# A change to a kernel

A Trainium2 kernel in raw Bass. Each change is traced through the code before it is run; then its result is given, and at the end why.

## The inputs

From the reference program:

~~~python
D_MODEL = 1024
BATCH = 1
SEQ = 256
DEPTH = 2
CHUNK = 64
N_EVEN = (DEPTH + 1) // 2
N_ODD = DEPTH // 2
EPS = 1e-6
NEG_INF = -1e30
HEAD_DIM = 64
A_HEADS = 8
A_KV_HEADS = 2
A_GROUP = A_HEADS // A_KV_HEADS
A_WINDOW = 128
A_WIN_CHUNKS = A_WINDOW // CHUNK
B_HEADS = 8
B_LEFT_CHUNKS = 8
B_MAX_REL = 256
A_Q_W = A_HEADS * HEAD_DIM
A_KV_W = A_KV_HEADS * HEAD_DIM
B_W = B_HEADS * HEAD_DIM
IN_W = A_Q_W + 2 * A_KV_W + 3 * B_W
IN_SPLITS = [A_Q_W, A_Q_W + A_KV_W, A_Q_W + 2 * A_KV_W, A_Q_W + 2 * A_KV_W + B_W, A_Q_W + 2 * A_KV_W + 2 * B_W]
MIX_W = A_Q_W + B_W
C_HEADS = 16
C_Q_LORA = 384
C_KV_LORA = 256
C_NOPE = 64
C_ROPE = 32
C_QK = C_NOPE + C_ROPE
C_V = 64
ROPE_THETA = 10000.0
Q_BLOCK = 128
D_FF = 2816
N_EXPERTS = 8
TOP_K = 2
EXPERT_FF = 3584
kernel_name = "hybrid_chunk_causal_swa_u2_mla_moe"
~~~

The reference program's inputs, by name, type and shape:

~~~text
x: float32 [1, 256, 1024]
ev_attn_norm: float32 [1, 1024]
ev_w_in: float32 [1, 1024, 2304]
ev_a_q_norm: float32 [1, 64]
ev_a_k_norm: float32 [1, 64]
ev_a_sinks: float32 [1, 8]
ev_b_q_norm: float32 [1, 64]
ev_b_k_norm: float32 [1, 64]
ev_b_rel_bias: float32 [1, 8, 513]
ev_w_out: float32 [1, 1024, 1024]
ev_ffn_norm: float32 [1, 1024]
ev_w_gate: float32 [1, 1024, 2816]
ev_w_up: float32 [1, 1024, 2816]
ev_w_down: float32 [1, 2816, 1024]
od_attn_norm: float32 [1, 1024]
od_w_dq: float32 [1, 1024, 384]
od_q_a_norm: float32 [1, 384]
od_w_uq: float32 [1, 384, 1536]
od_w_dkv: float32 [1, 1024, 288]
od_kv_a_norm: float32 [1, 256]
od_w_ukv: float32 [1, 256, 2048]
od_q_norm: float32 [1, 96]
od_k_norm: float32 [1, 96]
od_w_o: float32 [1, 1024, 1024]
od_ffn_norm: float32 [1, 1024]
od_router: float32 [1, 1024, 8]
od_e_gate: float32 [1, 8, 1024, 3584]
od_e_up: float32 [1, 8, 1024, 3584]
od_e_down: float32 [1, 8, 3584, 1024]
~~~

## The kernel

This version passes the check below. Parts that the changes do not touch are left out, as marked.

~~~python
from contextlib import ExitStack
import numpy as np
import concourse.bass as bass
from concourse import mybir
ALU = mybir.AluOpType
ACT = mybir.ActivationFunctionType
AX = mybir.AxisListType
F32 = mybir.dt.float32
F32R = mybir.dt.float32r
I32 = mybir.dt.int32
U32 = mybir.dt.uint32
P = 128
D = 1024
KD = D // P
SEQ = 256
TB = SEQ // P
# ... lines 17 to 20 left out
HD = 64
A_HEADS, A_KV, B_HEADS = 8, 2, 8
# ... lines 23 to 28 left out
N_EXP = 8
E_FF = 3584
CAP = 128
CAP_N = 64
OVER = 4
PAIRS = N_EXP // 2
SLOTS = 2 * (PAIRS + OVER)
OVER_AT = SLOTS + 1
NW = 512
RING = 7
PIECE = KD * NW
SPLITS = 4
QUARTER = PIECE // 4
# ... lines 42 to 49 left out
E_RING = 8
E_PIECE = RING * PIECE // E_RING
# ... lines 52 to 55 left out
HALVED_AT, CUT_AT = E_RING + 3, E_RING + 4
CUT = 2048
E_PIECES = 3 * E_KIND
O_RAW = 5 * E_PIECE
# ... lines 60 to 72 stand in the diff
N_TURN_AFTER = {6: 2, 10: 3}
N_T_BANK = (0, 2)
N_D_BANK = 6
PLAIN = 1
WIDES = 3
LAST_SLOT = SLOTS - 1
SLOT_RANKS = (7, 3, 0, 4, 1, 5, 2, 6)
NOBODY = 4.0 * SEQ
# ... lines 81 to 98 left out
C_ID, C_TRI, C_IOTA, C_DIST, C_MASK, C_ROT = 0, 128, 256, 384, 768, 1152
# ... lines 100 to 102 left out
G_FWD = {0: 0, 1: KD, 2: 2 * KD, 3: 3 * KD}
# ... lines 104 to 106 left out
G_AK, G_BQ, G_BK, G_CQ, G_CK = (G_AQ + i for i in range(1, 6))
# ... lines 108 to 125 left out
    for b, at, keys in ((0, 0, P), (1, P, 2 * P)):
# ... lines 127 to 141 left out
def plan(w):
    pieces, quarters = [], []
    def add(stage, src, nk, n, place, kind="", c=0):
        per = 2 if n <= NW else 1
        first = len(quarters)
        for k in ROW_ORDER.get((stage, c), range(0, nk, per)):
            quarters.append((len(pieces), k, min(per, nk - k)))
        pieces.append(dict(stage=stage, src=src, nk=nk, n=n, place=place, kind=kind, c=c, per=per,
                           q0=first, q1=len(quarters)))
# ... lines 151 to 156 left out
    place = 3
# ... lines 158 to 175 left out
        at = [first + i for i, (c, _) in enumerate(O_ORDER) if c == j]
# ... lines 177 to 210 left out
def trunk(nc, a, out):
# ... lines 212 to 224 left out
    with ExitStack() as ctx:
        def sb(name, shape, dt=F32):
            return ctx.enter_context(nc.sbuf_tensor(name, shape, dt))
        def sem(name):
            return ctx.enter_context(nc.semaphore(name))
        ring = sb("ring", [P, RING, PIECE])
        beside = sb("beside", [P, E_PIECE])
        with nc.sbuf_tensor("w_plain", [P, 2, SPLITS * QUARTER], F32) as w_plain:
# ... lines 233 to 240 stand in the diff
        hT_hi = sb("hT_hi", [P, KD, SEQ], F32R)
        hT_lo = sb("hT_lo", [P, KD, SEQ], F32R)
        with nc.sbuf_tensor("aT_plain", [P, 2 * 5 * SEQ], F32) as aT_plain:
# ... lines 244 to 252 stand in the diff
        gq = sb("gq", [P, C_QK])
        gk = sb("gk", [P, C_QK])
        sinks = sb("sinks", [P, A_HEADS])
        sinks_neg = sb("sinks_neg", [P, A_HEADS])
# ... lines 257 to 267 left out
        NORM = 66
        scratch = ring[:, 5:7, :].rearrange("p a b -> p (a b)")
        proj = scratch[:, 0:TB * IN_W].rearrange("p (t n) -> p t n", t=TB)
        ring_flat = ring[:, :, :].rearrange("p a b -> p (a b)")
# ... lines 272 to 278 stand in the diff
        kbuf = [part.rearrange("p (t n) -> p t n", t=TB)
                for part in (ring_flat[:, O_RAW + O_SLOTS * QUARTER:O_RAW + O_SLOTS * QUARTER + k_size],
# ... lines 281 to 317 left out
        bank = [ctx.enter_context(nc.psum_tensor(f"bank{i}", [P, NW], F32)) for i in range(8)]
        arrived = [sem(f"arrived{i}") for i in range(RING)]
        o_arrived = [sem(f"o_arrived{i}") for i in range(O_SLOTS)]
        e_arrived = [sem(f"e_arrived{i}") for i in range(E_RING)]
# ... lines 322 to 351 left out
        x_added = sem("x_added")
# ... lines 353 to 435 left out
        def in_copy(i, t):
            n = lin[i]["n"]
            dst, src = dest["in"](t, i, n), bank[4 + 2 * (i % 2) + t][:, 0:n]
            if i == 0:
                dst = dst.rearrange("p (g two d) -> p two g d", two=2, d=HD)
# ... lines 441 to 475 left out
        gate_t = sb("gate_t", [P, TB, SLOTS + 1])
        cnt = sb("cnt", [P, 8, N_EXP])
        ids_f = sb("ids_f", [P, SLOTS + 2])
        ids = sb("ids", [1, SLOTS + 2], I32)
# ... lines 480 to 490 stand in the diff
        e_lo_at = [w_lo[:, p, :].rearrange("p (a n) -> p a n", a=8) for p in range(SPLITS)]
# ... lines 492 to 504 stand in the diff
        spread = ones[:, :].rearrange("p (t j e) -> p t j e", t=TB, j=N_EXP)
        out_halves = out[0].rearrange("s (b d) -> (s b) d", b=2)
        router = cst[:, C_DIST:C_DIST + KD * N_EXP]
        router_gained = cst[:, C_DIST + KD * N_EXP:C_DIST + 2 * KD * N_EXP]
# ... lines 509 to 531 left out
        n_used = sem("n_used")
        n_silu = sem("n_silu")
        n_block = sem("n_block")
        n_hidden = sem("n_hidden")
        n_turned = sem("n_turned")
# ... lines 537 to 545 stand in the diff
        scattered = sem("scattered")
        FACTOR = {"in": (NORM, rinv_ready, 1), "dq": (NORM, rinv_ready, 3), "dkv": (NORM, rinv_ready, 3),
# ... lines 548 to 551 left out
        X_ADDS = {0: 0, 1: 4, 2: 8, 3: 12}
# ... lines 553 to 560 left out
        def upto(s, each, more):
            loop, fixed = s
            return each * fixed + more if loop is None else loop * each + (each * fixed + more)
        FIRST = (None, -1)
        def opening(s):
            return s[0] is None and s[1] == FIRST[1]
        def starts(s):
            return s[0] is None and s[1] == 0
        def per_step(s, even, more, unit=1):
            return upto(s, 2 * unit, unit * (more + (1 if even else 2)))
# ... lines 571 to 591 left out
        def _(sp):
# ... lines 593 to 619 left out
            for n, p in enumerate(pieces):
# ... lines 621 to 641 left out
                dst = ring[:, p["place"], 0:p["nk"] * p["n"]].rearrange("p (k n) -> p k n", k=p["nk"])
                sp.dma_start(dst, p["src"]).then_inc(arrived[p["place"]], 16)
# ... lines 644 to 662 left out
            sp.wait_ge(lo_ready, split_under(O_RAW // E_PIECE))
# ... lines 664 to 680 left out
            sp.wait_ge(quarter_used, NQ)
            for m in range(1, HALVED_AT - E_RING):
# ... lines 683 to 690 stand in the diff
                sp.wait_ge(n_used, m + 1)
                load(0, 2 * E_RING + m, e_ring(2 * E_RING + m), e_arrived[m])
            for i in (*range(E_RING + BESIDE, 2 * E_RING), *range(2 * E_RING + BESIDE, E_PIECES)):
                sp.wait_ge(n_used, i - E_RING + 1)
                load(0, i, e_ring(i), e_arrived[i % E_RING])
            def load_tail(e):
                i, ends = E_PIECES - 1, (0, E_PIECE - 2 * D, E_PIECE - D, E_PIECE)
                for m, signal in enumerate((e_arrived[i % E_RING], *tail_arrived)):
                    load(e, i, e_ring(i)[:, ends[m]:ends[m + 1]], signal, slice(ends[m], ends[m + 1]))
            def load_narrow(s, final=False):
# ... lines 701 to 706 stand in the diff
                        sp.wait_ge(lo_ready, upto(s, EQ, split_of_piece(E_PIECES - E_RING + i) - EQ))
                    if final and i == E_PIECES - 1:
# ... lines 709 to 711 left out
            def load_wide(s):
                e = sp.value_load(ids[0:1, bass.ds(upto(s, 2, 2), 1)], min_val=0, max_val=N_EXP - 1)
                for i in range(E_PIECES):
                    if i < E_RING:
                        sp.wait_ge(n_used, upto(s, E_PIECES, 2 * E_PIECES - E_RING + i + 1))
                    else:
                        sp.wait_ge(lo_ready, upto(s, EQ, split_of_piece(i - E_RING)))
                    load(e, i, e_ring(i), e_arrived[i % E_RING], narrow=False)
            sp.wait_ge(route_ready, 1)
            over = sp.value_load(ids[0:1, OVER_AT:OVER_AT + 1], min_val=0, max_val=OVER)
# ... lines 722 to 732 left out
            sp.wait_ge(x_stored, 16)
# ... lines 734 to 740 left out
        def experts_pe(pe, three, turn_norm):
# ... lines 742 to 745 left out
            def turn_late(t):
                pe.wait_ge(hT_hi_ready, 3 * KD + 2)
                pe.wait_ge(x_added, X_ADDS[3] - TB + t + 1)
# ... lines 749 to 791 left out
            def place(b=7):
                for t in range(TB):
                    mm = pe.matmul(bank[b][:, 0:3], oh[:, t, 0:CAP], pick_t[:, t, :], start=(t == 0), stop=(t == 1))
                mm.then_inc(placed, 1)
# ... lines 796 to 811 left out
            def quarter(s, n):
                pe.wait_ge(lo_ready, upto(s, EQ, NQ + n + 1))
# ... lines 814 to 823 left out
            def wide(s):
                def turn(g):
                    ends = ((4 * g + 3) // CHUNK_K + 1) * CHUNK_K * P
                    pe.wait_ge(e_hidden, upto(s, E_UNITS, -(-ends // NW)))
                    for b in range(4):
                        chunk, r = divmod(4 * g + b, CHUNK_K)
                        at = chunk * CHUNK_K * P
                        mm = pe.transpose(bank[T_BANK[g % 2]][:, b * P:(b + 1) * P],
                                          ye_act[:, at + r:at + CHUNK_K * P:CHUNK_K], ident)
                    mm.then_inc(e_turned, 1)
                up0 = E_KIND * E_UNITS // 2
                down0 = 2 * up0
# ... lines 836 to 843 stand in the diff
                        pe.wait_ge(e_silu, upto(s, E_UNITS, min(2 * (n - up0) + 1, E_UNITS - 1)))
                    if n == down0 - 2:
                        pe.wait_ge(e_silu, upto(s, E_UNITS, E_UNITS))
                        turn(0)
                    if n == down0:
                        pe.wait_ge(e_hidden, upto(s, E_UNITS, max(U_BANK.index(b) for b in D_BANK) + 1))
                    if n >= down0 and (n - down0) % 4 == 0:
                        pe.wait_ge(e_aT_lo, upto(s, 7, (n - down0) // 4 + 1))
                    quarter(s, n)
# ... lines 853 to 860 stand in the diff
                even = not opening(s)
                nth = after_next(s)
                def turn(g):
                    pe.wait_ge(n_hidden, upto(nth, 4, 2 if g == 0 else 4))
# ... lines 865 to 876 left out
                def runs(i, at, n):
                    if is_beside(s, i) and i == CUT_AT and at < CUT - HALF < at + n:
                        return (at, CUT - HALF - at), (CUT - HALF, at + n - (CUT - HALF))
                    return ((at, n),)
                def here(i):
                    if is_beside(s, i):
# ... lines 883 to 888 stand in the diff
                    pe.wait_ge(n_rows, upto(nth, 1, 1))
                for i in range(2 * E_KIND):
                    up, k = divmod(i, E_KIND)
                    here(i)
                    if i == E_KIND // 2 and opening(s):
                        pe.wait_ge(n_rows, 1)
# ... lines 895 to 901 stand in the diff
                            return halved[g][:, at:at + n]
                        if is_beside(s, i) and i == CUT_AT:
                            col = g * HALF + at
                            return cut[0][:, col:col + n] if col < CUT else cut[1][:, col - CUT:col - CUT + n]
# ... lines 906 to 908 left out
                    for b, (at, n) in enumerate(N_BLOCKS):
# ... lines 910 to 912 left out
                        if k == KD - 1 and b < 3:
                            mm.then_inc(n_block, 1)
                    mm.then_inc(n_used, 1)
# ... lines 916 to 926 stand in the diff
                pe.wait_ge(n_hidden, upto(nth, 4, 3))
                turn(1)
                for k in range(2 * HALF_K):
# ... lines 930 to 934 left out
                    if k in N_TILES_AT:
                        pe.wait_ge(n_actT_ready, upto(nth, 4, N_TILES_AT[k] + 1))
# ... lines 937 to 941 left out
                    if any((E_UNITS * (j + 1) - 1) // 2 == k for j in range(E_KIND)):
                        mm.then_inc(n_used, 1)
# ... lines 944 to 956 left out
            over = pe.value_load(ids[0:1, OVER_AT:OVER_AT + 1], min_val=0, max_val=OVER)
# ... lines 958 to 964 left out
        def _(pe):
# ... lines 966 to 1064 left out
            def out_quarter(q):
# ... lines 1066 to 1071 left out
                hi, lo = (aT_hi, aT_lo) if k < 4 else (hT_hi, hT_lo)
# ... lines 1073 to 1183 left out
            def ffn():
# ... lines 1185 to 1194 left out
                for n in stage_pieces("ffn"):
# ... lines 1196 to 1206 left out
                    for q in range(p["q0"], p["q1"]):
                        if p["kind"] == "down":
                            hi, lo = hidden_at(c)
# ... lines 1210 to 1251 left out
        def experts_act(act, link):
            for m in range(2):
                act.wait_ge(hT_turned, 4 * 3 + m + 1)
                act.activation(xT(0, slice(2 * m, 2 * m + 2), slice(0, SEQ)),
                               bank[2 + m][:, :].rearrange("p (a n) -> p a n", a=2), ACT.Copy).then_inc(hT_hi_ready, 1)
            act.activation(rt[:, 0:1], eps[:, 0:1], ACT.Sqrt)
            def half_squares(half, col):
                act.wait_ge(x_added, X_ADDS[3] - TB + TB * half)
# ... lines 1260 to 1269 left out
            act.activation(xT(1, slice(0, KD // 2), slice(0, P)), bank[2][:, :].rearrange("p (a n) -> p a n", a=4),
                           ACT.Copy).then_inc(hT_hi_ready, 1)
# ... lines 1272 to 1282 left out
            for t in range(TB):
                o = act.activation(route[:, 13, t:t + 1], route[:, 12, t:t + 1], ACT.Exp,
                                   scale=rinv[:, NORM + t:NORM + t + 1])
# ... lines 1286 to 1293 left out
            for m in range(2):
                act.wait_ge(rows_turned, m + 1)
                act.activation(n_rowsT[:, :, m * CAP_N:(m + 1) * CAP_N],
# ... lines 1297 to 1303 stand in the diff
            def split(s, n):
                i = piece_at(n)
                if new_piece(n):
# ... lines 1307 to 1316 stand in the diff
                    act.activation(eT_hi[:, g % 2 * NW:(g % 2 + 1) * NW], bank[T_BANK[g % 2]][:, :], ACT.Copy)\
                       .then_inc(e_aT_hi, 1)
                down0 = E_KIND * E_UNITS
                for n in range(EQ):
                    if n + AHEAD < EQ:
                        split(s, n + AHEAD)
# ... lines 1323 to 1329 stand in the diff
                    if n == down0 - 2:
                        turned(0)
                    if n >= down0 and (n - down0) % 4 == 1 and n + 4 < EQ:
                        turned((n - down0) // 4 + 1)
                    if n == 73:
# ... lines 1335 to 1352 stand in the diff
                    else:
                        act.wait_ge(n_used, upto(nth, E_PIECES, E_KIND))
                    act.activation(n_act[:, at:at + n], bank[b][:, 0:n], ACT.Silu, scale=rinv_cur).then_inc(n_silu, 1)
                for g, (first, tiles) in enumerate(N_TURNS):
                    act.wait_ge(n_turned, upto(nth, 4, g + 1))
                    act.activation(n_actT[:, first * P:(first + tiles) * P], bank[N_T_BANK[g % 2]][:, 0:tiles * P],
                                   ACT.Copy).then_inc(n_actT_ready, 1)
                if after == "wide":
                    take_gathered(per_step(s, True, 2, 2) - 1, ROW_BANKS)
                    for n in range(2):
                        split(s, n)
                elif after == "narrow":
# ... lines 1365 to 1377 stand in the diff
                wide((None, pair))
            act.wait_ge(route_ready, 1)
            over = act.value_load(ids[0:1, OVER_AT:OVER_AT + 1], min_val=0, max_val=OVER)
# ... lines 1381 to 1387 left out
        def _(act):
            step = [0]
            def link(ins):
                step[0] += 1
                ins.then_inc(act_step, 1)
                act.wait_ge(act_step, step[0])
            split = [0]
            def split_to(q1):
                while split[0] < min(q1, NQ):
# ... lines 1397 to 1403 left out
                    elif n == 1:
                        act.wait_ge(arrived[p["place"]], 16)
                    elif p["stage"] == "o":
                        act.wait_ge(o_arrived[(q - first_o) % O_SLOTS], 16 * ((q - first_o) // O_SLOTS + 1))
                    elif k0 == 0:
                        act.wait_ge(arrived[p["place"]], 16 * (p["turn"] + 1))
# ... lines 1410 to 1415 left out
            def square_sums(n):
# ... lines 1417 to 1425 left out
                act.activation(rt[:, NORM:NORM + TB], ss[:, NORM:NORM + TB], ACT.Sqrt, bias=eps[:, 0:1],
                               scale=1.0 / D).then_inc(norm_sqrt, 1)
            def norm(n):
# ... lines 1429 to 1433 left out
                for k in range(KD):
# ... lines 1435 to 1442 left out
                    act.activation(hT_hi[:, k, :], bank[k // 2][:, (k % 2) * SEQ:(k % 2 + 1) * SEQ], ACT.Copy,
                                   scale=g_cols[:, G_FWD[n] + k:G_FWD[n] + k + 1]).then_inc(hT_hi_ready, 1)
# ... lines 1445 to 1448 left out
            def projection(stage, then=None):
                for i, c in stage_lin(stage):
# ... lines 1451 to 1453 left out
                    if not c["add"]:
                        act.wait_ge(quarter_used, p["q1"])
                        scale = 1.0
                        if stage in FACTOR:
                            col, ready, n = FACTOR[stage]
                            act.wait_ge(ready, n)
                            scale = rinv[:, col:col + 1]
# ... lines 1461 to 1464 left out
            def in_evict(i):
                act.wait_ge(quarter_used, pieces[i]["q1"])
                act.wait_ge(rinv_ready, 1)
                dst, src = in_copy(i, 0)
# ... lines 1469 to 1488 left out
            def heads0():
                act.wait_ge(rows_loaded, 48)
                for i in range(STEPS0):
                    for u in (0, 1) if i == 0 else ():
# ... lines 1493 to 1495 left out
                        if turns_k(u):
                            o = act.activation(kT_of(u), src[:, SEQ:2 * SEQ], ACT.Copy,
                                               scale=g_cols[:, G_AK:G_AK + 1])
                        o.then_inc(qkT_ready, 2)
                    n = i - 2
                    if 0 <= n < HEADS0:
# ... lines 1502 to 1504 left out
                        flat = slope(g) if g < A_HEADS else 1.0
# ... lines 1506 to 1516 left out
                    if i in TURN_STEP:
# ... lines 1518 to 1522 left out
                        else:
                            act.activation(qT0[:, u % 2, :], bank[0][:, 0:SEQ], ACT.Copy,
                                           scale=g_cols[:, G_BQ:G_BQ + 1])
                            act.activation(kT_of(u), bank[0][:, SEQ:2 * SEQ], ACT.Copy,
                                           scale=g_cols[:, G_BK:G_BK + 1]).then_inc(qkT_ready, 2)
# ... lines 1528 to 1658 left out
            for i, c in stage_lin("uq"):
# ... lines 1660 to 1669 left out
                for c0, c1 in zip(cuts, cuts[1:]):
                    o = act.activation(qc(0, c0, c1), bank[4 + 2 * (i % 2)][:, c0 - cuts[0]:c1 - cuts[0]], ACT.Copy,
                                       scale=rinv[:, 2:3])
# ... lines 1673 to 1681 left out
            def key_value_out(j):
                i, c = stage_lin("ukv")[j]
                act.wait_ge(quarter_used, first_ukv + j + 1)
                for t in range(TB if j > 1 else 1):
                    act.activation(kv(t, j * NW, (j + 1) * NW), bank[4 + 2 * (i % 2) + t][:, :], ACT.Copy,
                                   scale=rinv[:, 64 + t:65 + t]).then_inc(copied_act, 1)
# ... lines 1688 to 1726 left out
        def experts_dve(dve, projection, split_to, link):
# ... lines 1728 to 1743 left out
            dve.tensor_copy(xT(1, slice(2, 4), slice(P, SEQ)), late_half(1)).then_inc(hT_lo_ready, 1)
# ... lines 1745 to 1748 left out
            wide = lambda v: v.unsqueeze(2).to_broadcast([P, TB, N_EXP])
# ... lines 1750 to 1770 left out
            iota = cst[:, C_IOTA:C_IOTA + CAP]
# ... lines 1772 to 1784 left out
            dve.wait_ge(counted, 2)
            link(dve.tensor_copy(cnt[:, 0, :], bank[4][:, SEQ:SEQ + 8]))
# ... lines 1787 to 1798 stand in the diff
                    dve.tensor_tensor(hT_lo[:, 4 * m:4 * m + 4, 0:CAP],
                                      bank[banks[m]][:, :].rearrange("p (a n) -> p a n", a=4),
                                      hT_hi[:, 4 * m:4 * m + 4, 0:CAP].bitcast(F32), ALU.subtract).then_inc(e_lo, 1)
# ... lines 1802 to 1813 left out
            def split(s, n):
                dve.wait_ge(hi_ready, upto(s, EQ, NQ + n + 1))
                dve.tensor_tensor(e_lo_at[place_of(n)], eights(e_quarter(n)), e_hi_at[place_of(n)].bitcast(F32),
                                  ALU.subtract).then_inc(lo_ready, 1)
            def next_cur(s, narrow, last=False):
# ... lines 1819 to 1821 left out
                dve.wait_ge(cur_ready, per_step(s, narrow, 1))
# ... lines 1823 to 1829 stand in the diff
                                          iota[:, 0:CAP_N].unsqueeze(1).to_broadcast([P, 2, CAP_N]),
                                          cur[:, t:t + 1], None, ALU.is_equal)
# ... lines 1832 to 1836 left out
            def wide(s, final=False):
                def turned(g):
                    dve.wait_ge(e_aT_hi, upto(s, 7, g + 1))
                    at = slice(g % 2 * NW, (g % 2 + 1) * NW)
                    dve.tensor_tensor(eT_lo[:, at], bank[T_BANK[g % 2]][:, :], eT_hi[:, at].bitcast(F32), ALU.subtract)\
                       .then_inc(e_aT_lo, 1)
                down0 = E_KIND * E_UNITS
                for n in range(EQ):
                    ended = ended_banks("up", n)
                    if n + AHEAD < EQ and not ended:
                        split(s, n + AHEAD)
                    if ended:
                        dve.wait_ge(quarter_used, upto(s, EQ, NQ + n + 1))
                        dve.wait_ge(e_silu, upto(s, E_UNITS, ended[-1] + 1))
                    for b in ended:
                        at = slice(b * NW, (b + 1) * NW)
                        dve.scalar_tensor_tensor(ye_act[:, at], bank[U_BANK[b]][:, :], rinv_cur, ye_act[:, at], ALU.mult,
                                                 ALU.mult).then_inc(e_hidden, 1)
                    if n == down0 - 2:
                        turned(0)
                    if n + AHEAD < EQ and ended:
                        split(s, n + AHEAD)
                    if n == 18:
                        next_cur(s, False, final)
# ... lines 1861 to 1869 stand in the diff
                if opening(s):
                    dve.wait_ge(sorted_ready, 1)
                elif s[0] is not None:
                    dve.wait_ge(spare_ready, 1)
                if after == "wide":
# ... lines 1875 to 1887 stand in the diff
                    else:
                        dve.wait_ge(n_used, upto(nth, E_PIECES, 2 * E_KIND))
# ... lines 1890 to 1901 stand in the diff
                wide((None, pair))
            dve.wait_ge(route_ready, 1)
            over = dve.value_load(ids[0:1, OVER_AT:OVER_AT + 1], min_val=0, max_val=OVER)
# ... lines 1905 to 1911 left out
        def _(dve):
# ... lines 1913 to 1917 left out
            def link(ins):
                step[0] += 1
                ins.then_inc(dve_step, 1)
                dve.wait_ge(dve_step, step[0])
            split = [0]
            def split_to(q1):
                while split[0] < min(q1, NQ):
# ... lines 1925 to 1929 left out
                    dve.tensor_tensor(w_lo[:, q % SPLITS, 0:m], raw_quarter(q),
                                      w_hi[:, q % SPLITS, 0:m].bitcast(F32), ALU.subtract).then_inc(lo_ready, 1)
# ... lines 1932 to 1979 left out
            def in_evict(i):
                dve.wait_ge(quarter_used, pieces[i]["q1"])
                dst, src = in_copy(i, 1)
# ... lines 1983 to 2282 left out
        def _(pool):
# ... lines 2284 to 2287 left out
            def link(ins):
                step[0] += 1
                ins.then_inc(pool_step, 1)
                pool.wait_ge(pool_step, step[0])
# ... lines 2292 to 2345 left out
            pool.dma_start(acf[:, 0:D], a["od_ffn_norm"].to_broadcast([P, D])).then_inc(gain_row_loaded, 16)
            pool.wait_ge(gain_row_loaded, 16)
            for t in range(TB):
# ... lines 2349 to 2355 stand in the diff
            pool.memset(gate_t[:, :, N_EXP:], 0.0)
            pool.memset(pos_t[:, :, N_EXP:], -1.0)
# ... lines 2358 to 2371 left out
            def by_slot(dst, src, nt):
# ... lines 2373 to 2378 left out
                link(pool.tensor_tensor(v[:, :, :, 0:2], v[:, :, :, 0:2], v[:, :, :, 2:4], ALU.add))
                return pool.tensor_tensor(dst.unsqueeze(3), v[:, :, :, 0:1], v[:, :, :, 1:2], ALU.add)
# ... lines 2381 to 2392 stand in the diff
                link(pool.memset(cnt[:, 2, :], 0.0))
                for e in range(1, N_EXP):
                    link(pool.tensor_tensor(cnt[:, 2, e:e + 1], cnt[:, 2, e - 1:e], cnt[:, 1, e - 1:e], ALU.add))
                at = 2 * WIDES + 1
                pool.tensor_copy(pos_t[:, :, LAST_SLOT], pos_t[:, :, at])
                pool.tensor_copy(gate_t[:, :, LAST_SLOT], gate_t[:, :, at])
                link(pool.tensor_copy(ids_f[:, LAST_SLOT:LAST_SLOT + 1], ids_f[:, at:at + 1]))
                for o in range(OVER):
                    slot = 2 * WIDES + 1 + 2 * o
                    link(pool.tensor_scalar(cnt[:, 3, :], cnt[:, 2, :], float(o), None, ALU.is_equal))
                    link(pool.tensor_tensor(cnt[:, 3, :], cnt[:, 3, :], cnt[:, 1, :], ALU.mult))
                    pick = cnt[:, 3, :].unsqueeze(1).to_broadcast([P, TB, N_EXP])
                    link(pool.tensor_tensor(R(9), R(1), pick, ALU.mult))
                    link(row_sum(pos_t[:, :, slot], R(9), R(3)))
                    link(pool.tensor_scalar(pos_t[:, :, slot], pos_t[:, :, slot], -1.0, None, ALU.add))
                    pool.tensor_copy(pos_t[:, :, slot + 1], pos_t[:, :, slot])
                    pool.tensor_scalar(pos_t[:, :, slot], pos_t[:, :, slot], -float(CAP), None, ALU.add)
                    link(pool.tensor_tensor(R(9), R(6), pick, ALU.mult))
                    link(row_sum(gate_t[:, :, slot], R(9), R(3)))
                    pool.tensor_copy(gate_t[:, :, slot + 1], gate_t[:, :, slot])
                    link(pool.tensor_tensor(cnt[:, 3, :], cnt[:, 3, :], cst[:, C_IOTA:C_IOTA + N_EXP], ALU.mult))
# ... lines 2414 to 2451 stand in the diff
        "od_e_gate", "od_e_up", "od_e_down"]
def kernel(**inputs):
# ... lines 2454 to 2467 left out
~~~

## The check

Each version is built for the chip and then run in the instruction-level simulator with its race detector on. The run must end, and the outputs must be finite and agree with the reference within bounds. A version can fail by a data race, a semaphore race, a deadlock, NaN or inf, wrong values, a read of memory that it has not written, or a refusal by the build. The simulator fills memory that was never written with NaN and refuses most reads of bytes that still belong to an earlier tile.

## Change 1, to the kernel above

~~~diff
--- before.py
+++ after.py
@@ -60,13 +60,16 @@
 E_UNITS = E_PIECE // NW
 HALF_K = 14
 CHUNK_K = HALF_K // 2
-G_BANK = (4, 5, 0, 1, 2, 3, 6)
-U_BANK = (7, 4, 5, 0, 1, 2, 3)
+G_BANK = (4, 5, 0, 1, 2, 3, 7)
+U_BANK = (6, 4, 5, 0, 1, 2, 3)
 D_BANK = (4, 5)
 T_BANK = (6, 7)
 ROW_BANKS = (1, 3)
 N_FIRST_BANKS = (7, 6)
 N_PLACE_BANK = 1
+W_PLACE_BANK = 6
+S_BANK = (4, 5, 6, 7)
+STORE_AT = 14
 N_BLOCKS = ((0, 512), (512, 512), (1024, 512), (1536, 256))
 N_TURNS = ((0, 4), (4, 3), (7, 4), (11, 3))
 N_TILES_AT = {0: 0, 4: 1, 14: 2, 18: 3}
@@ -233,8 +236,13 @@
             pass
         w_hi = sb("w_hi", [P, SPLITS, QUARTER], F32R)
         w_lo = sb("w_lo", [P, SPLITS, QUARTER], F32R)
-        flat = sb("flat", [P, 2 * TB * D])
-        xres = flat[:, 0:TB * D].rearrange("p (t d) -> p t d", t=TB)
+        xres = sb("xres", [P, TB, D])
+        with nc.sbuf_tensor("upper", [P, TB * D], F32) as upper:
+            pass
+        with nc.sbuf_tensor("cut_plain", [P, E_PIECE - CUT], F32) as cut_plain:
+            pass
+        flat_r = sb("flat_r", [P, E_PIECE - CUT], F32R)
+        rowsT = sb("rowsT", [P, TB * D - (E_PIECE - CUT)])
         h = sb("h", [P, TB, D])
         with nc.sbuf_tensor("hT_plain", [P, 2 * KD * SEQ], F32) as hT_plain:
             pass
@@ -244,9 +252,9 @@
             pass
         aT_hi = sb("aT_hi", [P, 5, SEQ], F32R)
         aT_lo = sb("aT_lo", [P, 5, SEQ], F32R)
-        gs = flat[:, TB * D:TB * D + TB * NW].rearrange("p (t n) -> p t n", t=TB)
+        gs = upper[:, 0:TB * NW].rearrange("p (t n) -> p t n", t=TB)
         act_t = sb("act_t", [P, TB, NW])
-        y = flat[:, TB * D + TB * NW:]
+        y = upper[:, TB * NW:]
         cst = sb("cst", [P, C_ALL])
         ones = sb("ones", [P, P])
         g_cols = sb("g_cols", [P, G_ALL])
@@ -272,7 +280,7 @@
         o_raw = [ring_flat[:, O_RAW + m * QUARTER:O_RAW + (m + 1) * QUARTER] for m in range(O_SLOTS)]
         head_half = [ring_flat[:, (E_RING - 2 + m) * E_PIECE:(E_RING - 1 + m) * E_PIECE] for m in range(2)]
         hf = h[:, :, :].rearrange("p t n -> p (t n)")
-        gsf = flat[:, TB * D:TB * D + TB * NW]
+        gsf = upper[:, 0:TB * NW]
         g_rows = gsf[0:G_ALL, 0:P]
         acf = act_t[:, :, :].rearrange("p t n -> p (t n)")
         k_size = TB * C_QK
@@ -480,11 +488,11 @@
         cur = sb("cur", [P, TB])
         pick_t = sb("pick_t", [P, TB, 3])
         idx_t = sb("idx_t", [P, 3], U32)
-        idx_next, idx_cur, zero_u = (idx_t[:, i:i + 1] for i in range(3))
-        gates = sb("gates", [P, 7])
-        lower = gates[:, 6:7]
-        next_pair, cur_pair = gates[:, 0:2], gates[:, 2:4]
-        gate_cur, rinv_cur, seen_rows, seen_y = (gates[:, i:i + 1] for i in range(2, 6))
+        idx_last = idx_t[:, 0:1]
+        gates = sb("gates", [P, 8])
+        lower, seen_y = gates[:, 6:7], gates[:, 7:8]
+        next_three, cur_three = gates[:, 0:3], gates[:, 3:6]
+        tok_next, tok_cur, gate_cur, rinv_cur = (gates[:, i:i + 1] for i in (0, 3, 4, 5))
         oh = act_t
         e_hi_at = [w_hi[:, p, :].rearrange("p (a n) -> p a n", a=8) for p in range(SPLITS)]
         e_hi_at += [hT_hi[:, :, CAP:2 * CAP]]
@@ -492,13 +500,17 @@
         e_lo_at += [hT_lo[:, :, CAP:2 * CAP]]
         eT_hi = aT_hi[:, :, :].rearrange("p a n -> p (a n)")
         eT_lo = aT_lo[:, :, :].rearrange("p a n -> p (a n)")
-        ye = beside[:, 0:D]
-        ye_act = flat[:, 0:E_FF]
-        n_act = flat[:, 0:E_FF // 2]
-        n_actT = flat[:, E_FF // 2:E_FF]
-        n_rowsT = flat[:, E_FF:E_FF + NW].rearrange("p (a n) -> p a n", a=4)
+        y_last = cut_plain[:, 0:NW]
+        yn_hi, yn_lo = flat_r[:, 0:NW], flat_r[:, NW:2 * NW]
+        hot_n = flat_r[:, 2 * NW:2 * NW + SEQ]
+        hot_w = flat_r[:, 2 * NW + SEQ:2 * NW + 2 * SEQ]
+        yw_hi, yw_lo = w_hi[:, 0, :], w_lo[:, 0, :]
+        ye_act = beside[:, :]
+        n_act = beside[:, 0:E_FF // 2]
+        n_actT = beside[:, E_FF // 2:E_FF]
+        n_rowsT = rowsT[:, :].rearrange("p (a n) -> p a n", a=4)
         halved = [aT_plain[:, 0:HALVED], hT_plain[:, 0:E_PIECE - HALVED]]
-        cut = [hT_plain[:, KD * SEQ:KD * SEQ + CUT], flat[:, CUT:E_PIECE]]
+        cut = [hT_plain[:, KD * SEQ:KD * SEQ + CUT], cut_plain[:, :]]
         besides = [beside[:, :]] + [w_plain[:, m, 0:E_PIECE] for m in range(2)]
         key, rank, narrow_by = (cnt[:, i, :] for i in (4, 5, 6))
         higher = kr[:, :, :].rearrange("p t n -> p (t n)").rearrange("p (e f) -> p e f", e=N_EXP)
@@ -537,9 +549,11 @@
         n_actT_ready = sem("n_actT_ready")
         sorted_ready = sem("sorted_ready")
         x_stored = sem("x_stored")
+        y_lo_ready = sem("y_lo_ready")
+        spread_done = sem("spread_done")
+        results_added = sem("results_added")
         placed = sem("placed")
         idx_ready = sem("idx_ready")
-        idx_taken = sem("idx_taken")
         gate_taken = sem("gate_taken")
         rows_turned = sem("rows_turned")
         y_ready = sem("y_ready")
@@ -683,8 +697,6 @@
                 load(0, E_RING + m, besides[m], beside_arrived[m])
             load(0, HALVED_AT, halved[1], beside_arrived[HALVED_AT - E_RING], slice(HALVED, E_PIECE))
             load(0, CUT_AT, cut[0], beside_arrived[CUT_AT - E_RING], slice(0, CUT))
-            sp.wait_ge(x_added, X_ADDS[3])
-            sp.dma_start(out[0].rearrange("(t p) d -> p t d", p=P), xres[:, :, :]).then_inc(x_stored, 16)
             sp.wait_ge(logits_done, 1)
             load(0, CUT_AT, cut[1], beside_arrived[CUT_AT - E_RING], slice(CUT, E_PIECE))
             for m in range(BESIDE):
@@ -701,6 +713,9 @@
                 at = slice(LAST_SLOT, LAST_SLOT + 1) if final else bass.ds(upto(s, 2, 1), 1)
                 e = sp.value_load(ids[0:1, at], min_val=0, max_val=N_EXP - 1)
                 for i in range(E_PIECES):
+                    if final and i == STORE_AT:
+                        sp.wait_ge(results_added, upto(s, 1, 1))
+                        sp.dma_start(out[0].rearrange("(t p) d -> p t d", p=P), xres[:, :, :]).then_inc(x_stored, 16)
                     if i >= E_RING or starts(s):
                         sp.wait_ge(n_used, upto(s, E_PIECES, E_PIECES - E_RING + i + 1))
                     else:
@@ -836,8 +851,6 @@
                 for n in range(EQ):
                     if n in (0, 2):
                         pe.wait_ge(e_lo, upto(s, 2, n // 2 + 1))
-                    if n == 3:
-                        pe.wait_ge(gate_taken, per_step(s, False, 1))
                     if n == up0:
                         pe.wait_ge(idx_ready, per_step(s, False, 2))
                     if up0 <= n < up0 + 4:
@@ -853,8 +866,9 @@
                     if n >= down0 and (n - down0) % 4 == 1 and n + 4 < EQ:
                         turn((n - down0) // 4 + 1)
                     if n == 24:
+                        pe.wait_ge(y_lo_ready, per_step(s, False, 0))
                         pe.wait_ge(slot_ready, per_step(s, False, 2))
-                        place()
+                        place(W_PLACE_BANK)
                     if n == 72:
                         slot_half_rows(bank[0])
             def narrow(s, after="wide"):
@@ -883,6 +897,21 @@
                         pe.wait_ge(beside_arrived[i - E_RING], 32 if i in (HALVED_AT, CUT_AT) else 16)
                     else:
                         pe.wait_ge(e_arrived[i % E_RING], narrow_arrived(s, even, i))
+                def spread():
+                    parts = [lambda t, g: (hot_n[g * CAP_N:(g + 1) * CAP_N, t * P:(t + 1) * P],
+                                           [part[g * CAP_N:(g + 1) * CAP_N, :] for part in (yn_hi, yn_lo)])]
+                    if not starts(s):
+                        parts.insert(0, lambda t, g: (hot_w[:, t * P:(t + 1) * P],
+                                                      [part[:, g * NW:(g + 1) * NW] for part in (yw_hi, yw_lo)]))
+                    pe.wait_ge(y_lo_ready, per_step(s, True, 0))
+                    for t in range(TB):
+                        for n, part in enumerate(parts):
+                            for m in range(2):
+                                for g in range(2):
+                                    hot, ys = part(t, g)
+                                    mm = pe.matmul(bank[S_BANK[2 * t + g]][:, :], hot, ys[m], start=(n == m == 0),
+                                                   stop=(n == len(parts) - 1 and m == 1))
+                    mm.then_inc(spread_done, 1)
                 if opening(s):
                     pe.wait_ge(first_rows_half, 1)
                 else:
@@ -895,7 +924,7 @@
                     if i == E_KIND and opening(s):
                         pe.wait_ge(idx_ready, 1)
                     elif i == E_KIND:
-                        pe.wait_ge(y_ready, per_step(s, even, 0))
+                        pe.wait_ge(results_added, upto(s, 1, 1))
                         pe.wait_ge(idx_ready, per_step(s, even, 1 if after == "nothing" else 2))
                     def weights(g, at, n):
                         if is_beside(s, i) and i == HALVED_AT:
@@ -916,11 +945,14 @@
                     if i == 2 and opening(s):
                         pe.wait_ge(slot_ready, 1)
                         place()
+                    elif i == 2:
+                        spread()
                     if i == 13 and opening(s):
                         pe.wait_ge(n_silu, 4)
                         pe.wait_ge(slot_ready, 2)
                         place(N_PLACE_BANK)
                     if i == 5 and after == "wide":
+                        pe.wait_ge(results_added, upto(s, 1, 1))
                         pe.wait_ge(slot_ready, per_step(s, True, 2))
                         place()
                 turn(0)
@@ -1297,7 +1329,7 @@
                                bank[N_FIRST_BANKS[m]][:, 0:4 * CAP_N].rearrange("p (a n) -> p a n", a=4), ACT.Copy)\
                    .then_inc(first_rows_half if m == 0 else n_rows, 1)
             act.wait_ge(idx_ready, 1)
-            act.activation(cur_pair, next_pair, ACT.Copy).then_inc(gate_taken, 1)
+            act.activation(cur_three, next_three, ACT.Copy).then_inc(gate_taken, 1)
             def take_half_rows(turned, src):
                 act.wait_ge(rows_turned, turned)
                 act.activation(n_rowsT, src[:, :].rearrange("p (a n) -> p a n", a=4), ACT.Copy).then_inc(n_rows, 1)
@@ -1307,10 +1339,10 @@
                     act.wait_ge(e_arrived[i % E_RING], wide_arrived(s, i))
                 act.wait_ge(quarter_used, upto(s, EQ, NQ + same_place_before(n) + 1))
                 act.activation(e_hi_at[place_of(n)], eights(e_quarter(n)), ACT.Copy).then_inc(hi_ready, 1)
-            def next_pair_taken(s, narrow):
-                act.wait_ge(y_ready, per_step(s, narrow, 1))
+            def next_taken(s, narrow):
+                act.wait_ge(y_lo_ready, per_step(s, narrow, 1))
                 act.wait_ge(idx_ready, per_step(s, narrow, 2))
-                act.activation(cur_pair, next_pair, ACT.Copy).then_inc(gate_taken, 1)
+                act.activation(cur_three, next_three, ACT.Copy).then_inc(gate_taken, 1)
             def wide(s):
                 def turned(g):
                     act.wait_ge(e_turned, upto(s, 7, g + 1))
@@ -1323,7 +1355,6 @@
                     ended = ended_banks("gate", n)
                     if ended:
                         act.wait_ge(quarter_used, upto(s, EQ, NQ + n + 1))
-                        act.wait_ge(x_stored, 16)
                     for b in ended:
                         act.activation(ye_act[:, b * NW:(b + 1) * NW], bank[G_BANK[b]][:, :], ACT.Silu, scale=rinv_cur)\
                            .then_inc(e_silu, 1)
@@ -1335,18 +1366,17 @@
                         take_half_rows(per_step(s, False, 2, 2), bank[0])
                 act.wait_ge(quarter_used, upto(s, EQ, NQ + EQ))
                 act.wait_ge(gate_taken, per_step(s, False, 1))
-                act.wait_ge(idx_taken, per_step(s, False, 1))
                 for half in range(2):
-                    o = act.activation(ye[:, half * NW:(half + 1) * NW], bank[D_BANK[half]][:, :], ACT.Copy,
+                    o = act.activation(yw_hi[:, half * NW:(half + 1) * NW], bank[D_BANK[half]][:, :], ACT.Copy,
                                        scale=gate_cur)
                 o.then_inc(y_ready, 1)
-                next_pair_taken(s, False)
+                next_taken(s, False)
             def narrow(s, after="wide"):
                 even = not opening(s)
                 nth = after_next(s)
                 act.wait_ge(gate_taken, per_step(s, even, 1))
                 if opening(s):
-                    act.wait_ge(x_stored, 16)
+                    act.wait_ge(n_used, E_RING + 1)
                 for b, (at, n) in enumerate(N_BLOCKS):
                     if b < 3:
                         act.wait_ge(n_block, upto(nth, 6, b + 1))
@@ -1365,13 +1395,13 @@
                     take_half_rows(per_step(s, even, 2, 2), bank[ROW_BANKS[0]])
                 act.wait_ge(n_used, upto(nth, E_PIECES, E_PIECES))
                 act.wait_ge(gate_taken, per_step(s, even, 1))
-                act.wait_ge(idx_taken, per_step(s, even, 1))
-                act.activation(ye[:, 0:NW], bank[N_D_BANK][:, :], ACT.Copy, scale=gate_cur).then_inc(y_ready, 1)
-                if after != "nothing":
-                    next_pair_taken(s, even)
+                result = y_last if after == "nothing" else yn_hi
+                act.activation(result, bank[N_D_BANK][:, :], ACT.Copy, scale=gate_cur).then_inc(y_ready, 1)
                 if after == "wide":
                     for n in range(2, AHEAD):
                         split(s, n)
+                if after != "nothing":
+                    next_taken(s, even)
             narrow(FIRST, "narrow")
             for pair in range(PLAIN):
                 narrow((None, pair))
@@ -1787,12 +1817,27 @@
             dve.wait_ge(e_once, 1)
             link(dve.tensor_scalar(route[:, 15, 0:TB], route[:, 13, 0:TB], 1.0, None, ALU.add))
             dve.reciprocal(route[:, 15, 0:TB], route[:, 15, 0:TB]).then_inc(weighed, 1)
-            def take_placed(b=7):
-                dve.tensor_scalar(idx_next, bank[b][:, 0:1], NOBODY, None, ALU.add)
-                dve.tensor_copy(next_pair, bank[b][:, 1:3]).then_inc(idx_ready, 1)
-            def take_halves_placed(b=7):
-                dve.tensor_scalar(idx_next, bank[b][:, 0:1], 2.0, lower, ALU.mult, ALU.add)
-                dve.tensor_copy(next_pair, bank[b][:, 1:3]).then_inc(idx_ready, 1)
+            def take_placed(b=7, last=False):
+                if last:
+                    dve.tensor_scalar(idx_last, bank[b][:, 0:1], 2.0, lower, ALU.mult, ALU.add)
+                dve.tensor_copy(next_three, bank[b][:, 0:3]).then_inc(idx_ready, 1)
+            def turn_hot(dst, tok):
+                for t in range(TB):
+                    dve.tensor_scalar(dst[:, t * P:(t + 1) * P], iota, NOBODY - t * P, tok, ALU.subtract, ALU.is_equal)
+            def low_results(s, narrow):
+                dve.wait_ge(y_ready, per_step(s, narrow, 1))
+                parts = [(yn_hi, yn_lo, N_D_BANK)] if narrow else \
+                    [(yw_hi[:, g * NW:(g + 1) * NW], yw_lo[:, g * NW:(g + 1) * NW], D_BANK[g]) for g in range(2)]
+                for hi, lo, b in parts:
+                    o = dve.scalar_tensor_tensor(lo, bank[b][:, :], gate_cur, hi.bitcast(F32), ALU.mult, ALU.subtract)
+                o.then_inc(y_lo_ready, 1)
+            def add_results(s):
+                dve.wait_ge(spread_done, upto(s, 1, 1))
+                for t in range(TB):
+                    for g in range(2):
+                        at = slice(g * NW, (g + 1) * NW)
+                        o = dve.tensor_tensor(xres[:, t, at], bank[S_BANK[2 * t + g]][:, :], xres[:, t, at], ALU.add)
+                o.then_inc(results_added, 1)
             def take_gathered(first, banks):
                 for m in range(2):
                     dve.wait_ge(e_hi, first + m)
@@ -1823,7 +1868,6 @@
             def placed_again(s, narrow):
                 dve.wait_ge(placed, per_step(s, narrow, 2))
                 dve.wait_ge(gate_taken, per_step(s, narrow, 1))
-                dve.wait_ge(idx_taken, per_step(s, narrow, 1))
             def half_slot():
                 for t in range(TB):
                     o = dve.tensor_scalar(oh[:, t, 0:CAP].rearrange("p (b n) -> p b n", b=2),
@@ -1861,9 +1905,10 @@
                         half_slot()
                     if n == 25:
                         placed_again(s, False)
-                        take_halves_placed()
+                        take_placed(W_PLACE_BANK, final)
                     if n >= down0 and (n - down0) % 4 == 1 and n + 4 < EQ:
                         turned((n - down0) // 4 + 1)
+                low_results(s, False)
             def narrow(s, after="wide"):
                 even = not opening(s)
                 nth = after_next(s)
@@ -1875,13 +1920,18 @@
                     next_cur(s, True)
                     dve.wait_ge(rows_turned, per_step(s, True, 1, 2))
                     full_slot()
+                    add_results(s)
                     placed_again(s, True)
                     take_placed()
+                    dve.wait_ge(idx_ready, per_step(s, True, 2))
+                    turn_hot(hot_w, tok_next)
                 elif after == "narrow":
                     next_cur(s, False)
                     half_slot()
                     placed_again(s, False)
-                    take_halves_placed(N_PLACE_BANK)
+                    take_placed(N_PLACE_BANK)
+                else:
+                    add_results(s)
                 for b, (at, n) in enumerate(N_BLOCKS):
                     if b < 3:
                         dve.wait_ge(n_block, upto(nth, 6, b + 4))
@@ -1890,12 +1940,16 @@
                     dve.wait_ge(n_silu, upto(nth, 4, b + 1))
                     dve.scalar_tensor_tensor(n_act[:, at:at + n], bank[4 + b][:, 0:n], rinv_cur, n_act[:, at:at + n],
                                              ALU.mult, ALU.mult).then_inc(n_hidden, 1)
+                if after != "nothing":
+                    turn_hot(hot_n, tok_cur)
                 if after == "wide":
                     take_gathered(upto(s, 2, 1), ROW_BANKS)
                     for n in range(AHEAD):
                         split(s, n)
+                if after != "nothing":
+                    low_results(s, True)
             dve.wait_ge(placed, 1)
-            take_halves_placed()
+            take_placed()
             narrow(FIRST, "narrow")
             for pair in range(PLAIN):
                 narrow((None, pair))
@@ -2349,7 +2403,6 @@
                 pool.wait_ge(x_added, X_ADDS[3] - TB + t + 1)
                 o = pool.tensor_tensor(h[:, t, NW:], xres[:, t, NW:], acf[:, NW:D], ALU.mult)
             o.then_inc(h_ready, 1)
-            link(pool.memset(zero_u, 0))
             R = lambda i: route[:, i, :].rearrange("p (t e) -> p t e", e=N_EXP)
             wide = lambda v: v.unsqueeze(2).to_broadcast([P, TB, N_EXP])
             w1, w2 = route[:, 15, 0:TB], route[:, 15, TB:2 * TB]
@@ -2381,12 +2434,9 @@
             link(by_slot(pos_t[:, :, 0:N_EXP], [R(8)[:, t, :] for t in range(TB)], TB))
             by_slot(gate_t[:, :, 0:N_EXP], [R(6)[:, t, :] for t in range(TB)], TB).then_inc(sorted_ready, 1)
             pool.wait_ge(sorted_ready, 1)
-            pool.wait_ge(idx_ready, 1)
-            pool.tensor_copy(idx_cur, idx_next).then_inc(idx_taken, 1)
             link(by_slot(ids_f[:, 0:N_EXP].unsqueeze(1), [iota_e], 1))
             pool.tensor_copy(ids[0:1, 0:N_EXP], ids_f[0:1, 0:N_EXP]).then_inc(ids_ready, 1)
             over = pool.value_load(ids[0:1, OVER_AT:OVER_AT + 1], min_val=0, max_val=OVER)
-            pool.wait_ge(x_stored, 16)
             def spares():
                 link(pool.tensor_tensor(R(1), R(8), narrow_by.unsqueeze(1).to_broadcast([P, TB, N_EXP]), ALU.add))
                 link(pool.tensor_scalar(R(1), R(1), 1.0 - CAP, None, ALU.add))
@@ -2414,38 +2464,15 @@
                     link(row_sum(ids_f[:, slot:slot + 1], cnt[:, 3:4, :], cnt[:, 0:1, :]))
                     link(pool.tensor_copy(ids_f[:, slot + 1:slot + 2], ids_f[:, slot:slot + 1]))
                 pool.tensor_copy(ids[0:1, at:SLOTS], ids_f[0:1, at:SLOTS]).then_inc(spare_ready, 1)
-            def add(s, even, to, results):
-                pool.wait_ge(y_ready, per_step(s, even, 1))
-                pool.tensor_tensor(seen_y, g_cols[:, 0:1], g_cols[:, 0:1], ALU.add)
-                pool.indirect_dma_start(to, bass.IndirectOffsetOnAxis(ap=idx_cur, axis=0), results, None,
-                                        bounds_check=to.shape[0] - 1, oob_is_err=False, compute_op=ALU.add)\
-                    .then_inc(scattered, 16)
-            def exchanged(s, even):
-                pool.wait_ge(idx_ready, per_step(s, even, 2))
-                pool.wait_ge(scattered, per_step(s, even, 1, 16))
-                pool.tensor_tensor(idx_cur, idx_next, zero_u, ALU.add).then_inc(idx_taken, 1)
-            def wide(s):
-                if starts(s):
-                    spares()
-                add(s, False, out[0], ye)
-                exchanged(s, False)
-            def narrow(s, after="wide"):
-                even = not opening(s)
-                add(s, even, out_halves, ye[:, 0:NW])
-                if after == "nothing":
-                    pool.wait_ge(scattered, per_step(s, even, 1, 16))
-                else:
-                    exchanged(s, even)
-            narrow(FIRST, "narrow")
-            for pair in range(PLAIN):
-                narrow((None, pair))
-                wide((None, pair))
-            with pool.Fori(0, over + (WIDES - 1 - PLAIN)) as u:
-                narrow((u, PLAIN))
-                wide((u, PLAIN))
-            narrow((over + (WIDES - 1), 0))
-            wide((over + (WIDES - 1), 0))
-            narrow((over + WIDES, 0), "nothing")
+            spares()
+            pool.wait_ge(x_stored, 16)
+            last = (over + WIDES, 0)
+            pool.wait_ge(y_ready, per_step(last, True, 1))
+            pool.tensor_tensor(seen_y, g_cols[:, 0:1], g_cols[:, 0:1], ALU.add)
+            pool.indirect_dma_start(out_halves, bass.IndirectOffsetOnAxis(ap=idx_last, axis=0), y_last, None,
+                                    bounds_check=out_halves.shape[0] - 1, oob_is_err=False, compute_op=ALU.add)\
+                .then_inc(scattered, 16)
+            pool.wait_ge(scattered, 16)
     return
 _INS = ["x", "ev_w_in", "ev_a_sinks", "ev_b_rel_bias", "ev_w_out", "ev_w_gate", "ev_w_up", "ev_w_down", "od_w_dq",
         "od_w_uq", "od_w_dkv", "od_w_ukv", "od_q_norm", "od_k_norm", "od_w_o", "od_ffn_norm", "od_router",
~~~

### Trace

1. Inventory, in diff order.
- Constants: `G_BANK` and `U_BANK` exchange banks 6 and 7. `W_PLACE_BANK`, `S_BANK` and `STORE_AT` are new.
- `flat` becomes `xres`, with `upper`, `cut_plain`, `flat_r` and `rowsT` over the other half. `gs`, `y` and `gsf` move to `upper`.
- `gates` grows to 8 columns with `next_three` and `cur_three`. `idx_last` replaces the next/current index pair.
- `y_last`, `yn_*`, `hot_*` and `yw_*` are new views. `ye_act`, `n_act` and `n_actT` move to `beside`.
- Semaphores `y_lo_ready`, `spread_done` and `results_added` are added; `idx_taken` goes.
- SP stores `xres` in the final narrow step at piece 14.
- PE wide loses its `gate_taken` wait at n == 3 and places into bank 6 at n == 24. PE narrow gains `spread()`.
- ACT copies three columns, evicts into `yw_hi`/`yn_hi`, loses `x_stored` and `idx_taken` waits, and in narrow moves `next_taken` behind the splits.
- DVE gains `turn_hot`, `low_results` and `add_results`.
- Pool runs `spares()` at once and keeps one indirect DMA.

2. Space and overlays. `E_PIECE` = 7*4096/8 = 3584, so `flat_r` has 1536 columns and `rowsT` 512, together 2048. With `xres` this equals the old 4096. In `flat_r`, 512 + 512 + 256 + 256 = 1536 fits exactly. `n_rowsT` is 4 by 128, which fits. `gates` grows by one column only.

3. Does `n_act` in `beside` overwrite the opening weights of piece 8? ACT waits `n_used` >= `E_RING + 1` = 9, which comes after that piece. Piece 8 uses banks 4 to 7 while the gate results sit in 0 to 3, and PE needs `n_silu` only at i == 13. No cycle results. The yn/hot bytes hold `cut[1]`, piece 12. `turn_hot(hot_n, ...)` follows the block with `n_used` >= 16, so that reuse is ordered.

4. Wide banks. The last entry of `G_BANK` is bank 7, and the placement goes to bank 6. DVE reads bank 6 at n == 25, and PE waits `idx_ready` at n == 28 before `U_BANK[0]` = 6. Is bank 6 free of the narrow result at n == 24? The wait on `y_lo_ready`, per_step(s, False, 0), is 2 for s = 0: opening plus narrow(0). It closes that. `turn(0)` into bank 6 needs two `e_hidden` units, which include up unit 0. `turn(1)` into bank 7 follows `e_silu` >= 7.

5. Spread. For s = 0, `y_lo_ready` >= 1 and only the narrow part exists; for s = 1 it is >= 3, wide(0). Banks 4..7 are free once the low-result reads finish. `start=(n == m == 0)` is true only on each bank's first matmul. The 64-row groups g = 0 and g = 1 use different banks. `results_added` is awaited at i == 5 before bank 7 and at i == 8 before the up banks. DVE's `add_results` needs only the PE's i == 2, so no cycle is present. Counts: s = 0 gives 1, the loop gives u+2, the last gives over+4, matching 1 + (over+1) + 2 narrow steps.

6. Values. `turn_hot` tests iota - (NOBODY - 128t) == tok. The placed value is token - NOBODY, since the old code added `NOBODY`, so a match means iota + 128t = token. An empty slot holds 0 and never matches. Both 64-partition halves carry the same tokens, as the narrow layout requires. The low part is bank*gate - hi. `hot_w` is built from `tok_next` after `idx_ready`, `hot_n` from `tok_cur` before this step's `low_results`. The matmul operands are written through F32R views.

7. Place 0 doubles as `yw_hi`/`yw_lo`. ACT writes it after all wide quarters are used. The following narrow's splits overwrite it after `n_block`, which PE raises after `spread()`; DVE has `spread_done`. That closes.

8. ACT and DVE at the end of narrow. ACT raises `y_ready`, splits 2..AHEAD-1, then waits `y_lo_ready`. DVE waits `hi_ready` for those splits, then runs `low_results`. This order terminates.

9. Who orders `cur_three` before its readers in wide? Narrow(0) on ACT ends with `act.activation(cur_three, next_three, ACT.Copy).then_inc(gate_taken, 1)`. Wide(0) then issues the splits of quarters AHEAD onward. When the first gate bank ends, ACT runs `act.activation(ye_act..., ACT.Silu, scale=rinv_cur)`. `rinv_cur` is a column of `cur_three`. The printed waits between are `quarter_used` ones only.

10. Did something order it before? PE waited `gate_taken` at n == 3 ahead of quarter 3, so `quarter_used` for quarter 3 carried the copy's completion back. The diff removes that wait. Could another chain carry it? PE quarter 3 waits `lo_ready` for split 3, fed by ACT's split 3. In the new order splits 2..AHEAD-1 stand before `next_taken`. If AHEAD is 4 or more, split 3 is issued before the copy and its `hi_ready` says nothing of it. The definition of AHEAD is left out; `e_hi_at` has five places, which suits four ahead. `e_lo` at n 0 and 2 is raised by `take_gathered`, also before `low_results`. The PE wait on `y_lo_ready` and DVE's `placed_again` wait on `gate_taken` come at 24 and 25, too late.

11. Does ACT's own order suffice? The Trainium skill's VectorE page reports that a ScalarE accumulator output used as the next op's `scale` is read stale without a semaphore; an intervening op hid the measured staleness of its cases, but no ordering rule is stated for ACT. The kernel itself waits on its own `gate_taken` before narrow's Silu and before reading `gate_cur`; wide's Silu has no such wait left. DVE's reads of `rinv_cur` follow `e_silu` and `gate_taken` users, so ACT's read is the one in doubt.

12. Remaining places. SP's store waits over+4 additions, and Pool waits `x_stored` before the indirect add, so DRAM accesses are ordered. Pool's `y_ready` target 2*over+8 equals 1 + 2(over+3) + 1. `idx_last` is written at the final wide's n == 25. `spares()` running earlier touches other slot columns than the first steps read; the waits of SP on the spare ids are left out.

13. Weighing. Banks, counts, values and overlays hold. The one access likely left unordered is ACT's Silu reading `rinv_cur` after ACT's own copy of `cur_three`, once the PE wait at n == 3 is gone and the copy has moved behind the splits. It is met in wide(0). The doubt lies in AHEAD and in how strictly same-engine order is judged. The forecast is a data race.

Verdict before the run: it fails with a data race (chance of passing: 40 in 100).

### Result

The version read memory that it had not written, or went out of bounds.

~~~text
RuntimeError: Attempt to read data for sbuf tensor flat_r (id: 14) accessed memory that's potentially conflicting with
  - cut_plain (line 242, 
~~~

## Trying a fix

The message says that a read through `flat_r` met bytes that may still belong to `cut_plain`; line 242 is its allocation line, and the rest is cut. `cut[1]` fills these bytes with half of piece 12, and `yn_hi` lies over their first 512 columns. In the opening step `low_results(s, True)` waits `per_step(FIRST, True, 1)` = -2 + 2 = 0, so it does not wait. ACT raises `y_ready` to 1 only after writing `yn_hi`, so DVE can read the old bytes first. The new call passes a fixed True, where ACT's count uses `even`, False when opening. The repair needs 1 there; inside `low_results` the narrow bank choice stays. The other printed calls with True are not reached in the opening step. A wait for the ACT access named in trace steps 9 to 11 is added in wide too.

~~~diff
--- before.py
+++ after.py
@@ -1355,4 +1355,5 @@
                     ended = ended_banks("gate", n)
                     if ended:
+                        act.wait_ge(gate_taken, per_step(s, False, 1))
                         act.wait_ge(quarter_used, upto(s, EQ, NQ + n + 1))
                     for b in ended:
@@ -1826,5 +1827,5 @@
                     dve.tensor_scalar(dst[:, t * P:(t + 1) * P], iota, NOBODY - t * P, tok, ALU.subtract, ALU.is_equal)
             def low_results(s, narrow):
-                dve.wait_ge(y_ready, per_step(s, narrow, 1))
+                dve.wait_ge(y_ready, per_step(s, narrow and not opening(s), 1))
                 parts = [(yn_hi, yn_lo, N_D_BANK)] if narrow else \
                     [(yw_hi[:, g * NW:(g + 1) * NW], yw_lo[:, g * NW:(g + 1) * NW], D_BANK[g]) for g in range(2)]
~~~

The opening low part now waits for `y_ready` 1, after `yn_hi` is written; later steps keep 2, 3 and onward. ACT raises it before waiting on `y_lo_ready`, so no cycle arises. The wide wait is 3 for s = 0, already issued by narrow(0)'s copy, so it cannot block. No space changes. The risk is a hidden fault in later steps, chiefly place 0, the earlier `spares()` and the left-out waits, which leaves the outcome moderately likely to pass. Chance of passing: 62 in 100.

The patched version passed the check.

The run confirms that with `low_results` held to 1 in the opening step the check passes; no chip ran the patched version. That hunk cures the fault and gives up no part of the change. The `gate_taken` wait in wide was not tested alone, rests on a guess at the left-out `AHEAD`, and may be more order than needed. "half of piece 12" is false: `slice(CUT, E_PIECE)` is 1536 of 3584 columns.

## Why change 1 failed

The rule is the simulator's: it refuses most reads of bytes that still belong to an earlier tile. Before the change DVE read no expert result; ACT wrote it to `ye`, and Pool's `add(s, even, ...)` waited `y_ready` with the step's own `even`, which gives 1 in the opening.

A chip would be harmed (not run): the low part would be formed from leftover weights and an unfinished sum. The same instruction reads `bank[N_D_BANK]`, which PE may be writing; the Trainium skill's PSUM page says such a collision raises an error and returns wrong reads.

The trace in hindsight. Step 8 stopped short. It said "ACT raises `y_ready`, splits 2..AHEAD-1, then waits `y_lo_ready`" and asked only whether the order terminates. It described the step before a wide; the opening has `after == "narrow"` and no such splits. It never evaluated DVE's `y_ready` target. Step 6 took the low part as bank*gate - hi with `hi` already written. Step 13's "Banks, counts, values and overlays hold" was false, and so was its claim that ACT's Silu was the one access likely left unordered. Step 9 was inexact in "The printed waits between are `quarter_used` ones only": `split` also prints a wait on `e_arrived` for a new piece.

Steps 4 and 5 ran `per_step` for s = 0 and s = 1, and step 12 for the last step, but none put `FIRST` into the new wait. ACT's side of the same step prints `act.wait_ge(gate_taken, per_step(s, even, 1))`, with `even`, where DVE's wait has `per_step(s, narrow, 1)` and is passed True. That contrast was there to see.

The race forecast in steps 9 to 13, ACT's Silu reading `rinv_cur` after its own copy, was not what the first run reported. The patched version adds a wait on `gate_taken` there, so its pass does not show whether that wait was needed.

To carry over. When a change adds a wait whose target comes from a step-counting helper, evaluate it for the opening step as well as the regular ones, and check that each flag passed means what the helper's parameter means; a target of 0 waits for nothing.
